# A change to a kernel

A Trainium2 kernel in raw Bass. Each change is traced through the code before it is run; then its result is given, and at the end why.

## The inputs

From the reference program:

~~~python
D_MODEL = 1024
BATCH = 1
SEQ = 128
DEPTH = 2
DEC_BATCH = 1
DEC_SEQ = 512
PAST_LEN = 128
GRID_W = 64
HEAD_DIM = 64
N_HEADS = D_MODEL // HEAD_DIM
H_RET = N_HEADS // 2
H_NA = N_HEADS - H_RET
RET_DK = HEAD_DIM
RET_DV = HEAD_DIM
RET_CHUNK = 128
WIN_R = 8
WIN_C = 16
NA_QB = 16
NA_KBW = NA_QB + WIN_C
NA_NCB = GRID_W // NA_QB
MLA_HEADS = N_HEADS
MLA_Q_LORA = 384
MLA_KV_LORA = 256
MLA_NOPE = 64
MLA_ROPE = 32
MLA_V = 64
MLA_SCALE = (MLA_NOPE + MLA_ROPE) ** -0.5
ROPE_BASE = 10000.0
D_FF = 4 * D_MODEL
Q_BLOCK = 128
N_A_LAYERS = (DEPTH + 1) // 2
N_C_LAYERS = DEPTH // 2
EPS = 1e-6
NEG_INF = -1e30
AC_IN = 2 * H_RET * RET_DK + 2 * H_RET * RET_DV + 3 * H_NA * HEAD_DIM
AC_OUT = H_RET * RET_DV + H_NA * HEAD_DIM
C_IN = MLA_Q_LORA + MLA_KV_LORA + MLA_ROPE
kernel_name = 'hybrid_retention_na_mla_flow_step'
~~~

The reference program's inputs, by name, type and shape:

~~~text
x_prompt: float32 [1, 128, 1024]
x_sample: float32 [1, 512, 1024]
state_ret_fwd: float32 [1, 1, 8, 64, 64]
state_ret_bwd: float32 [1, 1, 8, 64, 64]
cache_na_k: float32 [1, 1, 8, 128, 64]
cache_na_v: float32 [1, 1, 8, 128, 64]
cache_mla_ckv: float32 [1, 1, 128, 256]
cache_mla_kpe: float32 [1, 1, 128, 32]
c: float32 [1, 1024]
c_ctx: float32 [1024]
w_ada: float32 [2, 1024, 6144]
b_ada: float32 [2, 6144]
norm_gains: float32 [2, 4, 1024]
w_mlp_in: float32 [2, 1024, 4096]
w_mlp_out: float32 [2, 4096, 1024]
w_in_ac: float32 [1, 1024, 3584]
w_out_ac: float32 [1, 1024, 1024]
ret_decay_fwd: float32 [1, 8]
ret_decay_bwd: float32 [1, 8]
na_rpb: float32 [1, 8, 15, 31]
w_in_c: float32 [1, 1024, 672]
mla_q_norm: float32 [1, 384]
mla_kv_norm: float32 [1, 256]
w_uq: float32 [1, 384, 1536]
w_uk: float32 [1, 256, 1024]
w_uv: float32 [1, 256, 1024]
w_out_c: float32 [1, 1024, 1024]
~~~

## The kernel

This version passes the check below. Parts that the changes do not touch are left out, as marked.

~~~python
from contextlib import ExitStack
import concourse.bass as bass
from concourse import mybir
F32 = mybir.dt.float32
F32R = mybir.dt.float32r
ALU = mybir.AluOpType
ACT = mybir.ActivationFunctionType
AX = mybir.AxisListType
P = 128
D = 1024
KD = D // P
TL, TC = 512, 128
T = TL + TC
NP = 128
HALF = T // 2
ROWS, GRID_W = 8, 64
BLK = P // ROWS
NB = TL // P
HD = 64
NH = 8
NH_MLA = 16
KW = 32
NKEY = KW * ROWS
RPB_R, RPB_C = 15, 31
KQ, KKV = 3, 2
ROPE = 32
# ... lines 27 to 30 left out
MLA_SCALE = 96 ** -0.5
# ... lines 32 to 34 left out
PIECE = 1024
SHIFT1, SCALE1, GATE1, SHIFT2, SCALE2, GATE2 = range(6)
A1, G1, A2, G2 = range(4)
ROW_GAIN, ROW_C, ROW_CTX, ROW_QN, ROW_KVN, VROWS = 0, 64, 72, 80, 83, 85
NORMS = (("in0", KD), ("y0a", KD), ("in0m", KD), ("y0m", KD), ("in1", KD), ("cq", KQ), ("ckv", KKV),
         ("y1a", KD), ("in1m", KD), ("y1m", KD))
PIECES = (("ac", 20), ("rv", 4), ("nv", 4), ("out0", 8), ("mlp0", 16 * NCH), ("in_c", 6),
          ("uq", 8), ("uk", 2), ("uv", 2), ("out1", 8), ("mlp1", 16 * NCH))
UNITS = (("ac", 20, "a"), ("out0", 8, "d"), ("mlp0", 16 * NCH, None), ("in_c", 6, "a"), ("uq", 16, "ad"),
# ... lines 44 to 65 left out
PIECE_AT = first_of(PIECES)
UNIT_AT = first_of(UNITS)
EVAC = evacuations()
MOD_NO = {"in0": 0, "in0m": 1, "in1": 2, "in1m": 3}
N_NA = NH * (NB + 1)
N_MLA = NH_MLA * (NB + 1)
ADA_W = 256
N_ADA = 2 * 6 * D // ADA_W
ADA_RING = 3
# ... lines 75 to 81 stand in the diff
    top = ExitStack()
    with top:
        def sem(name):
            return top.enter_context(nc.semaphore(name))
        def sb(name, shape, dt=F32, stack=top):
            return stack.enter_context(nc.sbuf_tensor(name, shape, dt))
        def lay(offset, *rows):
            with ExitStack() as s:
                if offset:
                    sb(f"pad{len(pads)}", [P, offset * 256], stack=s)
                    pads.append(offset)
                return [sb(name, shape, dt, s) for name, shape, dt in rows]
        pads = []
        ps = top.enter_context(nc.psum_tensor("ps", [P, 8, 512], F32))
# ... lines 96 to 101 left out
        ident = sb("ident", [P, P])
        ones = sb("ones", [P, P])
        gnb = sb("gnb", [P, P])
        vecT = sb("vecT", [P, VROWS])
        badaT = sb("badaT", [P, 2, 48])
        mod = sb("mod", [P, 2, 48, 2])
        coef = sb("coef", [P, 2, 4, KD, 2])
        csil, cexp = sb("csil", [P, KD, 2]), sb("cexp", [P, 16])
        dec, lg, kpos, kdec = sb("dec", [P, 16]), sb("lg", [P, 8, 16]), sb("kpos", [P, 2]), sb("kdec", [P, 2, NH])
        rstd = sb("rstd", [P, T])
        rs = sb("rs", [P, 2, 5])
        eps = sb("eps", [P, 1])
        sq = sb("sq", [P, 2, T])
        nt = sb("nt", [P, 2, T])
        stage = sb("stage", [P, STAGE, PIECE])
        w_hi = sb("w_hi", [P, 2, PIECE], F32R)
        w_lo = sb("w_lo", [P, 2, PIECE], F32R)
        xtok, vrow, brow = lay(0, ("xtok", [P, 5, D], F32), ("vrow", [VROWS, P], F32), ("brow", [96, P], F32))
        ada_a, modrow_a = lay(64, ("ada_a", [P, ADA_RING, KD, ADA_W], F32), ("modrow_a", [2, 2, ADA_W], F32))
        ada_b, modrow_b = lay(44, ("ada_b", [P, ADA_RING, KD, ADA_W], F32), ("modrow_b", [2, 2, ADA_W], F32))
        ada_c, modrow_c = lay(112, ("ada_c", [P, ADA_RING, KD, ADA_W], F32), ("modrow_c", [2, 2, ADA_W], F32))
        ada_d, modrow_d = lay(100, ("ada_d", [P, ADA_RING, KD, ADA_W], F32), ("modrow_d", [2, 2, ADA_W], F32))
        oT, kzn, kz, rv, gate, nv, hA_hi, hA_lo = lay(
# ... lines 125 to 140 stand in the diff
        qm, km, vm, ck_hi, ck_lo, kmas, rope, ckn = lay(
            0, ("qm", [P, NH_MLA, T], F32), ("km", [P, NH_MLA, T + NP], F32), ("vm", [P, 6, D], F32),
            ("ck_hi", [P, KKV, T + NP], F32R), ("ck_lo", [P, KKV, T + NP], F32R), ("kmas", [P, T + NP], F32),
            ("rope", [P, TL], F32), ("ckn", [P, KKV, T + NP], F32))
        [cT] = lay(40, ("cT", [P, 6, T], F32))
        pastc, tokc, rt = lay(60, ("pastc", [P, 288], F32), ("tokc", [P, 288], F32), ("rt", [P, 2, TL], F32))
        cq_hi, cq_lo = lay(88, ("cq_hi", [P, KQ, T], F32R), ("cq_lo", [P, KQ, T], F32R))
        pM, pTM, smM = lay(112, ("pM", [P, 3, T], F32), ("pTM", [P, 2, T], F32), ("smM", [P, 3, 3], F32))
        [o6] = lay(40, ("o6", [P, 6, 2 * (T + NP)], F32R))
        [o2] = lay(126, ("o2", [P, 2, 2 * T], F32R))
        [ytok] = lay(0, ("ytok", [P, 5, D], F32))
        const_in, rows_in, x_in = sem("const_in"), sem("rows_in"), sem("x_in")
        ada_in = [sem(f"ada_in{n}") for n in range(ADA_RING)]
        decay_in, dist_in = sem("decay_in"), sem("dist_in")
        w_in = [sem(f"w_in{n}") for n in range(STAGE)]
        ret_in, na_in, na_bias_in, mla_in = sem("ret_in"), sem("na_in"), sem("na_bias_in"), sem("mla_in")
        stored = sem("stored")
        w_hi_done, w_lo_done = sem("w_hi_done"), sem("w_lo_done")
        unit_done, act_evac, dve_evac = sem("unit_done"), sem("act_evac"), sem("dve_evac")
# ... lines 160 to 165 left out
        v_done, v_out = sem("v_done"), sem("v_out")
# ... lines 167 to 170 left out
        g_exp, g_done, gn_mm, gn_cen, gn_sq, gn_var, gn_root, gn_done = [
            sem(n) for n in ("g_exp", "g_done", "gn_mm", "gn_cen", "gn_sq", "gn_var", "gn_root", "gn_done")]
        bias_zero, bm_done, past_t, past_out, nk_t, nk_out, nvs_done = [
            sem(n) for n in ("bias_zero", "bm_done", "past_t", "past_out", "nk_t", "nk_out", "nvs_done")]
# ... lines 175 to 178 left out
        cn_full, cn_hi, cn_lo = sem("cn_full"), sem("cn_hi"), sem("cn_lo")
        pc_t, pc_out, tok_t, tok_out, kmas_done, km_rope, qrope_done, vm_done, vm_out, km_zero, ctx_rope = [
            sem(n) for n in ("pc_t", "pc_out", "tok_t", "tok_out", "kmas_done", "km_rope", "qrope_done", "vm_done",
# ... lines 182 to 185 left out
        class Chain:
            def __init__(self, engine, name):
                self.engine, self.sem, self.n, self.at = engine, sem(name), 0, 0
            def link(self, instruction):
                self.n += 1
                instruction.then_inc(self.sem, 1)
                self.engine.wait_ge(self.sem, self.at + self.n)
        w_ac = i["w_in_ac"][0].rearrange("(k p) m -> p k m", p=P)
        mats = {
# ... lines 195 to 205 left out
        def piece_source(name, j):
# ... lines 207 to 211 left out
                return w_ac[:, 2 * j:2 * j + 2, c:c + 512]
            if name == "in_c":
                return mats[name][:, :, P * j:min(P * (j + 1), 704)]
# ... lines 215 to 221 stand in the diff
                    return mlp_in[layer][:, :, P * (CH * c + j):P * (CH * c + j + 1)]
                return mlp_out[layer][:, CH * c:CH * (c + 1), P * (j - CH):P * (j - CH + 1)]
            return mats[name][:, :, P * j:P * (j + 1)]
# ... lines 225 to 237 left out
        def piece_used(n):
            name = [x for x, k in PIECES if PIECE_AT[x] <= n][-1]
            j = n - PIECE_AT[name]
# ... lines 241 to 249 stand in the diff
        def act_split(act, n, at=0):
            if isinstance(at, int) and n + at >= PIECE_AT["end"]:
                return
            width = piece_width(n)
            act.wait_ge(w_in[n % STAGE], 16 * (n // STAGE + 1) + at * (16 // STAGE))
            if n >= 2:
                used, count = piece_used(n - 2)
                act.wait_ge(used, count + at)
            nc.scalar.activation(w_hi[:, n % 2, 0:width], stage[:, n % STAGE, 0:width], ACT.Copy)\
                .then_inc(w_hi_done, 1)
        def dve_split(dve, n, at=0):
            if isinstance(at, int) and n + at >= PIECE_AT["end"]:
                return
            width = piece_width(n)
            dve.wait_ge(w_hi_done, n + 1 + at)
            nc.vector.tensor_tensor(w_lo[:, n % 2, 0:width], stage[:, n % STAGE, 0:width],
                                    w_hi[:, n % 2, 0:width].bitcast(F32), ALU.subtract).then_inc(w_lo_done, 1)
# ... lines 267 to 278 left out
        o_hi = [x[:, 0:T] for x in o_tiles]
        o_lo = [x[:, T:2 * T] for x in o_tiles]
# ... lines 281 to 289 stand in the diff
        def _(sp):
            def load_piece(name, j):
                n = PIECE_AT[name] + j
                src = piece_source(name, j)
                if n >= STAGE:
                    sp.wait_ge(w_lo_done, n - STAGE + 1)
                dst = stage[:, n % STAGE, 0:piece_width(n)].rearrange("p (k m) -> p k m", k=src.shape[1])
                sp.dma_start(dst, src).then_inc(w_in[n % STAGE], 16)
            def load_pieces(name):
                for j in range(dict(PIECES)[name]):
                    load_piece(name, j)
            def load_mlp(layer):
                first = PIECE_AT[f"mlp{layer}"]
                with sp.Fori(0, NCH) as c:
                    for j in range(2 * CH):
                        n = first + j
                        sp.wait_ge(w_lo_done, n - STAGE + 1 + c * (2 * CH))
# ... lines 307 to 312 left out
            sp.dma_start(ident[:], i["c_ident"]).then_inc(const_in, 16)
# ... lines 314 to 327 left out
            sp.dma_start(xtok[:, NB, :], i["x_prompt"][0]).then_inc(x_in, 16)
            sp.dma_start(kpos[:], i["c_kpos"]).then_inc(decay_in, 16)
            sp.dma_start(dec[:, 0:8], i["ret_decay_fwd"].to_broadcast([P, NH])).then_inc(decay_in, 16)
            sp.dma_start(dec[:, 8:16], i["ret_decay_bwd"].to_broadcast([P, NH])).then_inc(decay_in, 16)
# ... lines 332 to 342 left out
            sp.wait_ge(v_done, 8)
            sp.dma_start(tpos[:], i["c_tpos"]).then_inc(ret_in, 16)
            sp.dma_start(state[0:64], i["state_ret_fwd"][0, 0].rearrange("h k v -> k h v")).then_inc(ret_in, 16)
# ... lines 346 to 351 stand in the diff
            sp.wait_ge(stored, 32)
            sp.wait_ge(ret_out, NH)
# ... lines 354 to 366 stand in the diff
            sp.dma_start(o["new_na_k"][0, 0].rearrange("h t d -> t h d"), nkt[:]).then_inc(stored, 16)
            for j in range(STAGE, 8):
                load_piece("out0", j)
# ... lines 370 to 372 left out
            sp.wait_ge(unit_done, UNIT_AT["in_c"])
            sp.wait_ge(ada_done, ADA_AT["out1"])
            sp.dma_start(pastc[:, 0:256], i["cache_mla_ckv"][0, 0]).then_inc(mla_in, 16)
            sp.dma_start(pastc[:, 256:288], i["cache_mla_kpe"][0, 0]).then_inc(mla_in, 16)
# ... lines 377 to 387 stand in the diff
            for g in range(2):
                sp.wait_ge(y_out, 4 * g + 4)
                cols = slice(512 * g, 512 * (g + 1))
                for r in range(ROWS):
                    dst = o["y_sample"][0, r * GRID_W:(r + 1) * GRID_W, cols].rearrange("(b c) d -> c b d", b=NB)
                    sp.dma_start(dst, ytok[r:P:ROWS, 0:NB, cols]).then_inc(stored, 16)
                sp.dma_start(o["y_prompt"][0, :, cols], ytok[:, NB, cols]).then_inc(stored, 16)
            sp.wait_ge(stored, 16 * 24)
        @block.tensor
        def _(pe):
            mm = nc.tensor.matmul
            def free_pair(g, at=0):
                if g >= 2:
                    a, d = EVAC[g - 2]
                    if a:
                        pe.wait_ge(act_evac, a + at)
                    if d:
                        pe.wait_ge(dve_evac, d + at)
            def unit(g, n, k_tiles, m, x_hi, x_lo, at=0, half_at=0, ready=None, base=0, wide=None):
                wide = wide or m
                pe.wait_ge(w_lo_done, n + 1 + at)
# ... lines 409 to 435 left out
            def spread_root(name):
                no = NORM_NO[name]
                pe.wait_ge(rs_ready, no + 1)
                for b in range(5):
                    last = mm(spread(name)[:, P * b:P * (b + 1)], rs[:, no % 2, b:b + 1].to_broadcast([P, P]),
                              ident[:], start=True, stop=True)
                last.then_inc(rstd_done, 1)
# ... lines 443 to 501 left out
            for part in range(2):
# ... lines 503 to 506 left out
                for j in range(4):
                    n = PIECE_AT["rv"] + 4 * part + j
                    pe.wait_ge(w_lo_done, n + 1)
                    for b in range(5):
                        for kk in range(2):
                            k = 2 * j + kk
                            xh, xl = [x[:, k, P * b:P * (b + 1)] for x in (hA_hi, hA_lo)]
                            wh, wl = [w[:, n % 2, 512 * kk:512 * (kk + 1)] for w in (w_hi, w_lo)]
# ... lines 515 to 658 left out
            def mlp(layer):
                g0, n0 = UNIT_AT[f"mlp{layer}"], PIECE_AT[f"mlp{layer}"]
# ... lines 661 to 676 left out
            g0, n0 = UNIT_AT["in_c"], PIECE_AT["in_c"]
# ... lines 678 to 680 left out
            nc.tensor.transpose(ps[0:ROPE, 7, 0:P], pastc[:, 256:288], ident[:]).then_inc(pc_t, 1)
            for j in range(6):
                unit(g0 + j, n0 + j, KD, P if j < 5 else 64, hM_hi, hM_lo, ready=h_ready("in1") if j == 0 else None)
                if j == 3:
                    pe.wait_ge(pc_out, 1)
                    sum_squares("cq")
# ... lines 687 to 710 stand in the diff
                        mm(out, wl, xh, start=k == 0, stop=False)
# ... lines 712 to 725 stand in the diff
                    mm(out, xl, wh, start=False, stop=False)
                    last = mm(out, xh, wh, start=False, stop=k == KKV - 1)
# ... lines 728 to 733 stand in the diff
                if b < NB:
                    for s in range(2):
                        last = mm(ps[:, 2 * (t % 2) + s, 0:HALF], q, km[:, h, HALF * s:HALF * (s + 1)],
# ... lines 737 to 748 left out
            def mla_values(t):
# ... lines 750 to 754 left out
                for j, kt in enumerate(tiles):
                    last = mm(ps[0:HD, 6 + t % 2, 0:P], vm[:, kt, HD * h:HD * (h + 1)],
                              pTM[:, t % 2, P * j:P * (j + 1)], start=j == 0, stop=j == len(tiles) - 1)
# ... lines 758 to 764 stand in the diff
                    mla_scores(t)
                if 2 <= t < N_MLA + 2:
# ... lines 767 to 774 left out
            pe.wait_ge(dve_evac, EVAC[-1][1])
# ... lines 776 to 784 left out
        def _(act):
# ... lines 786 to 828 left out
            def mod_rows(n):
# ... lines 830 to 833 left out
                f(modrow[:, n % 2, :], ps[0:2, n % 2, 0:ADA_W], ACT.Copy).then_inc(modrow_done, 1)
            act.wait_ge(rows_out, 1)
            f(cexp[:], vecT[:, ROW_C:ROW_C + 16], ACT.Exp, scale=-1.0).then_inc(c_exp, 1)
# ... lines 837 to 850 left out
            for j in range(20):
                act_split(act, j + 1)
                act.wait_ge(unit_done, j + 1)
# ... lines 854 to 861 left out
                elif kind == 3:
                    last = f(two(oT[:, 4 + m, :]), src, ACT.Copy, scale=HD ** -0.5)
                else:
# ... lines 865 to 870 stand in the diff
                    act.wait_ge(decay_arg, 1)
                    f(lg[:, 2, :], lg[:, 1, :], ACT.Ln).then_inc(decay_exp, 1)
                    act.wait_ge(decay_arg, 2)
                    f(kdec[:], kdec[:], ACT.Exp).then_inc(decay_exp, 1)
# ... lines 875 to 878 left out
            def ret_copy(h):
# ... lines 880 to 882 left out
                f(oT[rows, h // 2, TL:T], ps[0:64, 7, 0:P], ACT.Copy).then_inc(ret_out, 1)
            for h in range(NH):
# ... lines 885 to 891 left out
                f(dmat[:, h % 2, :], dmat[:, h % 2, :], ACT.Exp).then_inc(d_exp, 1)
# ... lines 893 to 895 left out
            for h in range(NH):
                act.wait_ge(fin_done, h + 1)
                f(fin[:, h, :], ps[:, 2 + h % 2, 0:HD], ACT.Copy).then_inc(fin_out, 1)
            act.wait_ge(kd_done, NH)
# ... lines 900 to 910 stand in the diff
                s = gn_step(n)
                if s is None:
                    continue
                if s % 2 == 0:
                    act.wait_ge(gn_cen, s // 2 + 1)
                    f(sq[:, 0, :], nt[:, 0, :], ACT.Square).then_inc(gn_sq, 1)
# ... lines 917 to 919 left out
            for m in range(4):
                act.wait_ge(past_t, m + 1)
                f(kzn[0:64, 2 * m, T:T + NP], ps[0:64, m, 0:P], ACT.Copy)
                f(kzn[64:P, 2 * m + 1, T:T + NP], ps[64:P, m, 0:P], ACT.Copy).then_inc(past_out, 1)
            for h in range(NH):
                act.wait_ge(nk_t, h + 1)
                c = HD * (h % 2)
                f(nkt[:, h, :], ps[:, 4 + h % 4, c:c + HD], ACT.Copy).then_inc(nk_out, 1)
            def na_exp(t):
# ... lines 929 to 933 left out
                f(pA[:, e, 0:w], s32[:, t % 2, 0:w], ACT.Exp, bias=smA[:, 1, e:e + 1],
                  accum_out=smA[:, 2, e:e + 1]).then_inc(na_e, 1)
            def na_copy(t):
# ... lines 937 to 940 left out
                f(pTA[:, t % 2, 0:w], ps[:, 2 + t % 2, 0:w], ACT.Copy).then_inc(na_pt, 1)
# ... lines 942 to 946 left out
            def mlp(layer):
                g0, n0 = UNIT_AT[f"mlp{layer}"], PIECE_AT[f"mlp{layer}"]
                base = layer * NCH * CH
                def chunk(c):
                    at, half = c * (2 * CH), c * CH
                    for j in range(2 * CH):
                        act_split(act, n0 + j + 1, at)
                        if j < CH:
# ... lines 955 to 957 left out
                            f(two(r32[:, j % 2, :]), pair(g0 + j), ACT.Relu).then_inc(act_evac, 1)
                            act.wait_ge(act_evac, EVAC[g0][0] + j + half)
# ... lines 960 to 969 left out
            for k in range(KD):
                f(h2_hi[:, k, :], oT[:, k, :], ACT.Copy).then_inc(o_hi_done, 1)
# ... lines 972 to 984 left out
            for k in range(KKV):
                f(ckn[:, k, TL:TL + NP], ps[:, 6, P * k:P * (k + 1)], ACT.Copy)
            act.wait_ge(km_zero, 1)
            f(kmas[96:P, TL:TL + NP], ps[0:ROPE, 7, 0:P], ACT.Copy).then_inc(pc_out, 1)
# ... lines 989 to 994 stand in the diff
                if j < 5:
                    act.wait_ge(act_evac, EVAC[g][0])
                    square("cq" if j < KQ else "ckv", j % KQ, cT[:, j, :])
# ... lines 998 to 1010 stand in the diff
                if h % 2 == 0:
                    act_split(act, PIECE_AT["uq"] + h // 2 + 1)
                act.wait_ge(unit_done, g + 1)
                if h == 0:
# ... lines 1015 to 1023 stand in the diff
            act.wait_ge(qrope_done, NH_MLA)
# ... lines 1025 to 1036 stand in the diff
                act.wait_ge(m_max, t + 1)
                if t >= 3:
                    act.wait_ge(m_t, t - 2)
# ... lines 1040 to 1046 left out
            def mla_copy(t):
                act.wait_ge(m_t, t + 1)
                if t >= 2:
                    act.wait_ge(m_pv, t - 1)
                w = T if t % 5 < NB else TC
                src = ps[:, 4:6, :].rearrange("p n c -> p (n c)")
                f(pTM[:, t % 2, 0:w], src[:, 0:w], ACT.Copy).then_inc(m_pt, 1)
            def head_high(h):
                act.wait_ge(m_out, 5 * (h + 1))
                rows = slice(64 * (h % 2), 64 * (h % 2) + 64)
                f(o_hi[h // 2][rows], qm[rows, h, :], ACT.Copy).then_inc(o_hi_done, 1)
            for t in range(N_MLA + 2):
                if t < N_MLA:
                    mla_exp(t)
                if t >= 2:
# ... lines 1062 to 1077 left out
            for k in range(KD):
                act.wait_ge(y_t, k + 1)
                src = ps[:, 2 * (k % 2):2 * (k % 2) + 2, :].rearrange("p n c -> p (n c)")[:, 0:T]
                f(ytok[:, :, P * k:P * (k + 1)], src.rearrange("p (b f) -> p b f", b=5), ACT.Copy).then_inc(y_out, 1)
        @block.vector
        def _(dve):
            chain = Chain(dve, "dve_chain")
            link = chain.link
            tt, ts, stt = nc.vector.tensor_tensor, nc.vector.tensor_scalar, nc.vector.scalar_tensor_tensor
# ... lines 1087 to 1090 left out
            def spread_ready(name):
                dve.wait_ge(rstd_done, NORM_NO[name] + 1)
                return spread(name)
# ... lines 1094 to 1119 left out
            def mod_columns(n):
# ... lines 1121 to 1128 left out
                if c % 4 == 3 and which is not None:
                    dve.wait_ge(mod_out, n + 1)
                    part = c // 4
                    for g in range(2):
                        gain = vecT[:, ROW_GAIN + 32 * layer + 8 * which:ROW_GAIN + 32 * layer + 8 * which + 8]
# ... lines 1134 to 1169 left out
            ts(w, w, 1e-30, None, ALU.max).then_inc(decay_arg, 1)
# ... lines 1171 to 1186 left out
            for s_ in range(2):
                last = ts(kdec[:, s_, :], out[:, 8 * s_:8 * s_ + 8], kpos[:, s_:s_ + 1], None, ALU.mult)
            last.then_inc(decay_arg, 1)
            back = lg[:, 0, 0:8]
# ... lines 1191 to 1196 stand in the diff
                    for n in range(25, 29):
                        dve_split(dve, n)
                dve.wait_ge(v_done, 4 * part + 4)
# ... lines 1200 to 1208 left out
            for h in range(NH):
# ... lines 1210 to 1224 left out
                for kt in range(5):
                    dve.wait_ge(rs_done, 5 * h + kt + 1)
                    if kt < NB:
                        c = ROWS * (48 - BLK * kt)
                        tt(sd[:, kt, :], ps[:, kt, :], dmat[:, h % 2, c:c + TL], ALU.mult).then_inc(sd_done, 1)
                    else:
                        tt(sd[:, 4, 0:P], ps[:, 6, 0:P], dmat[:, h % 2, 896:1024], ALU.mult).then_inc(sd_done, 1)
            dve.wait_ge(decay_exp, 3)
            for h in range(NH):
# ... lines 1234 to 1237 left out
                for s_ in range(2):
                    last = ts(kd[:, h % 2, HD * s_:HD * (s_ + 1)], ps[:, h % 2, c:c + HD], kdec[:, s_, h:h + 1], None,
                              ALU.mult)
                last.then_inc(kd_done, 1)
# ... lines 1242 to 1253 stand in the diff
                m = s // 2
                if s % 2 == 0:
                    if m:
                        dve.wait_ge(gn_done, m)
                    else:
                        dve.wait_ge(g_done, 4)
                    dve.wait_ge(gn_mm, 2 * m + 1)
                    tt(two(nt[:, 0, :]), two(oT[:, m, :]), ps[:, 4:6, 0:HALF], ALU.subtract).then_inc(gn_cen, 1)
                else:
                    dve.wait_ge(gn_mm, 2 * m + 2)
                    ts(two(rstd[:]), ps[:, 6:8, 0:HALF], EPS, None, ALU.add).then_inc(gn_var, 1)
# ... lines 1265 to 1267 left out
                    tt(oT[:, m, :], nt[:, 0, :], gate[:, m, :], ALU.mult).then_inc(gn_done, 1)
# ... lines 1269 to 1274 left out
            def na_rowmax(t):
# ... lines 1276 to 1278 left out
                if t % 10 < 8:
                    dve.wait_ge(bm_done, n + 1)
                    add = bm[:, n % 2, :]
                else:
                    add = bm[:, 0, NKEY:NKEY + NP]
# ... lines 1284 to 1314 left out
            def mlp(layer):
                g0, n0 = UNIT_AT[f"mlp{layer}"], PIECE_AT[f"mlp{layer}"]
                base = layer * NCH * CH
                dve.wait_ge(y_zero, layer + 1)
                def chunk(c):
                    at, half = c * (2 * CH), c * CH
                    for j in range(2 * CH):
# ... lines 1322 to 1330 left out
                        else:
                            dve.wait_ge(unit_done, g0 + j + 1 + at)
                            y = two(yT[:, j - CH, :])
                            tt(y, y, pair(g0 + j), ALU.add).then_inc(dve_evac, 1)
# ... lines 1335 to 1354 left out
            for k in range(KQ):
                if k >= 2:
                    dve.wait_ge(cn_lo, k - 1)
                link(tt(nt[:, k % 2, :], cT[:, k, :], rstd_q, ALU.mult))
# ... lines 1359 to 1379 stand in the diff
                    dve.wait_ge(qrope_done, h)
                for s_, (a, b) in enumerate(((0, HALF), (HALF, TL))):
# ... lines 1382 to 1385 left out
                dve.wait_ge(dve_evac, EVAC[g][1])
                tt(qm[64:96, h, 0:TL], rt[64:96, 0, :], rt[64:96, 1, :], ALU.add).then_inc(qrope_done, 1)
            dve_split(dve, PIECE_AT["uk"] + 1)
            dve_split(dve, PIECE_AT["uv"])
            dve_split(dve, PIECE_AT["uv"] + 1)
            for j in range(12):
# ... lines 1392 to 1398 stand in the diff
                dve.wait_ge(m_s, t + 1)
                if t >= 2:
# ... lines 1401 to 1404 left out
            def mla_norm(t):
# ... lines 1406 to 1408 left out
                ts(pM[:, e, 0:w], pM[:, e, 0:w], smM[:, 2, e:e + 1], None, ALU.mult).then_inc(m_p, 1)
            def mla_store(t):
# ... lines 1411 to 1413 left out
                nc.vector.tensor_copy(qm[rows, h, P * b:P * (b + 1)], ps[0:64, 6 + t % 2, 0:P]).then_inc(m_out, 1)
# ... lines 1415 to 1427 left out
        def _(pool):
# ... lines 1429 to 1433 left out
            nc.gpsimd.memset(gnb[0:64, 0:64], 1.0 / HD).then_inc(filled, 1)
            nc.gpsimd.memset(gnb[64:P, 64:P], 1.0 / HD).then_inc(filled, 1)
# ... lines 1436 to 1439 left out
            def add_squares(name):
                for k in range(1, NORM_K[name] - 1):
# ... lines 1442 to 1444 left out
                    sub(rstd[:], rstd[:], sq[:, k % 2, :], ALU.add).then_inc(added, 1)
            add_squares("in0")
            def low_parts(name, hi, lo):
                for k in range(KD):
# ... lines 1449 to 1459 stand in the diff
                m, b, h = n // 8, n % 8 // 2, 2 * (n // 8) + n % 2
                if n >= 2:
                    pool.wait_ge(na_max, 10 * ((n - 2) // 8) + (n - 2) % 8 + 1)
                u = (16, 8, 8, 0)[b]
                sub(bm[:, n % 2, 0:NKEY].rearrange("p (c r) -> p c r", r=ROWS),
                    bias[:, h, :, u:u + KW].rearrange("p r c -> p c r"),
                    mask[:, b, :].rearrange("p (c r) -> p c r", r=ROWS), ALU.add).then_inc(bm_done, 1)
# ... lines 1467 to 1479 left out
            nc.gpsimd.memset(kmas[64:P, :], 0.0).then_inc(km_zero, 1)
            pool.wait_ge(km_zero, 1)
            add_squares("cq")
            for k in range(KQ):
                pool.wait_ge(cn_hi, k + 1)
                sub(cq_lo[:, k, :], nt[:, k % 2, :], cq_hi[:, k, :].bitcast(F32), ALU.subtract).then_inc(cn_lo, 1)
            for k in range(KKV):
                pool.wait_ge(cn_hi, KQ + k + 1)
                sub(ck_lo[:, k, :], ckn[:, k, :], ck_hi[:, k, :].bitcast(F32), ALU.subtract).then_inc(cn_lo, 1)
            pool.wait_ge(cn_lo, KQ + KKV)
# ... lines 1490 to 1520 left out
def shape_constants():
# ... lines 1522 to 1531 left out
    tpos = np.broadcast_to(np.stack([time + 1, TL - time]), (P, 2, TL)).astype(np.float32)
    kpos = np.stack([P - 1 - part, part], axis=1).astype(np.float32)
    mask = np.zeros((P, NB, KW, ROWS), np.float32)
# ... lines 1535 to 1547 left out
    rope = np.concatenate([cos, sin, cos * MLA_SCALE, sin * MLA_SCALE]).astype(np.float32)
# ... lines 1549 to 1571 left out
~~~

## The check

Each version is built for the chip and then run in the instruction-level simulator with its race detector on. The run must end, and the outputs must be finite and agree with the reference within bounds. A version can fail by a data race, a semaphore race, a deadlock, NaN or inf, wrong values, a read of memory that it has not written, or a refusal by the build. The simulator fills memory that was never written with NaN and refuses most reads of bytes that still belong to an earlier tile.

## Change 1, to the kernel above

~~~diff
--- before.py
+++ after.py
@@ -75,7 +75,8 @@
 ADA_PARTS = (("start", 13), ("group", 14), ("out0", 7), ("mlp0", 7), ("out1", 7))
 ADA_AT = first_of(ADA_PARTS)
 ADA_SPLIT = ADA_AT["group"]
-GN_FIRST = 4
+GN_FIRST = 1
+GATE_AT = (12, 14, 16, 18)
 FIRST_KEY = (0, 64, 192, 256)
 SPAN = ((0, TL), (TL, T))
 def build(nc, i, o):
@@ -125,16 +126,18 @@
             0, ("oT", [P, KD, T], F32), ("kzn", [P, NH, T + NP], F32), ("kz", [P, NH, T], F32),
             ("rv", [P, 5, 512], F32), ("gate", [P, 4, T], F32), ("nv", [P, 5, 512], F32),
             ("hA_hi", [P, KD, T], F32R), ("hA_lo", [P, KD, T], F32R))
-        dmat, tpos, edec, qE, sd, state, kd, fin = lay(
-            94, ("dmat", [P, 2, 1024], F32), ("tpos", [P, 2, TL], F32),
-            ("edec", [P, 2, TL], F32), ("qE", [P, 2, TL], F32), ("sd", [P, 5, 512], F32),
+        dmat, tpos, sd, state, kd, fin = lay(
+            94, ("dmat", [P, 2, 1024], F32), ("tpos", [P, 2, TL], F32), ("sd", [P, 5, 512], F32),
             ("state", [P, NH, HD], F32), ("kd", [P, 2, P], F32), ("fin", [P, NH, HD], F32))
+        edec, qE = sq[:, :, 0:TL], nt[:, :, 0:TL]
         [dist] = lay(134, ("dist", [P, 1024], F32))
-        bias, mask, bm, kpast, vpast, s32, pA, pTA, smA, nkt, nvs = lay(
-            94, ("bias", [P, NH, ROWS, 48], F32), ("mask", [P, NB, NKEY], F32), ("bm", [P, 2, NKEY + NP], F32),
-            ("kpast", [P, NH, HD], F32), ("vpast", [P, NH, HD], F32), ("s32", [P, 2, 384], F32),
+        mask, bm, kpast, vpast, pA, pTA, smA, nkt, nvs = lay(
+            94, ("mask", [P, NB, NKEY], F32), ("bm", [P, 2, NKEY + NP], F32),
+            ("kpast", [P, NH, HD], F32), ("vpast", [P, NH, HD], F32),
             ("pA", [P, 3, 384], F32), ("pTA", [P, 2, 384], F32), ("smA", [P, 4, 3], F32),
             ("nkt", [P, NH, HD], F32), ("nvs", [P, 3, 512], F32))
+        [bias] = lay(121, ("bias", [P, NH, ROWS, 48], F32))
+        s32 = sq[:, :, 0:384]
         hM_hi, hM_lo, h2_hi, h2_lo, yT, r32, s2 = lay(
             0, ("hM_hi", [P, KD, T], F32R), ("hM_lo", [P, KD, T], F32R), ("h2_hi", [P, CH, T], F32R),
             ("h2_lo", [P, CH, T], F32R), ("yT", [P, KD, T], F32), ("r32", [P, 2, T], F32), ("s2", [P, 2, T], F32))
@@ -215,7 +218,7 @@
             if name == "uq":
                 return mats[name][:, :, 2 * P * j:2 * P * (j + 1)]
             if name in ("uk", "uv"):
-                return mats[name][:, j:j + 1, :]
+                return mats[name][:, :, 512 * j:512 * (j + 1)]
             if name.startswith("mlp"):
                 layer, c, j = int(name[3]), j // 16, j % 16
                 if j < CH:
@@ -241,9 +244,9 @@
             if name in ("rv", "nv"):
                 return v_done, j + 1 + 4 * (name == "nv")
             if name == "uv":
-                return vm_done, 12
+                return vm_done, 6 * (j + 1)
             if name == "uk":
-                return unit_done, UNIT_AT["uk"] + 8
+                return unit_done, UNIT_AT["uk"] + 4 * (j + 1)
             if name == "uq":
                 return unit_done, UNIT_AT["uq"] + 2 * j + 2
             return unit_done, UNIT_AT[name] + j + 1
@@ -281,9 +284,6 @@
         def gn_step(n):
             s = n - ADA_SPLIT - GN_FIRST
             return s if 0 <= s < 8 else None
-        def gate_step(n):
-            m = n - ADA_SPLIT
-            return m if m < 4 else None
         block = top.enter_context(nc.Block())
         grid = lambda x: x.rearrange("(r c) d -> c r d", c=GRID_W)
         @block.sync
@@ -346,6 +346,13 @@
             sp.dma_start(state[64:P], i["state_ret_bwd"][0, 0].rearrange("h k v -> k h v")).then_inc(ret_in, 16)
             for j in range(STAGE):
                 load_piece("out0", j)
+            sp.wait_ge(bias_zero, 1)
+            rpb = i["na_rpb"]
+            for c in range(BLK):
+                for r in range(ROWS):
+                    q = ROWS * c + r
+                    sp.dma_start(bias[q:q + 1, :, :, c + 1:c + 1 + RPB_C],
+                                 rpb[0:1, :, ROWS - 1 - r:2 * ROWS - 1 - r, :]).then_inc(na_bias_in, 16)
             sp.wait_ge(fin_out, NH)
             sp.dma_start(o["new_ret_fwd"][0, 0].rearrange("h k v -> k h v"), fin[0:64]).then_inc(stored, 16)
             sp.dma_start(o["new_ret_bwd"][0, 0].rearrange("h k v -> k h v"), fin[64:P]).then_inc(stored, 16)
@@ -354,13 +361,6 @@
             sp.dma_start(mask[:], i["c_mask"]).then_inc(na_in, 16)
             sp.dma_start(kpast[:], i["cache_na_k"][0, 0].rearrange("h t d -> t h d")).then_inc(na_in, 16)
             sp.dma_start(vpast[:], i["cache_na_v"][0, 0].rearrange("h t d -> t h d")).then_inc(na_in, 16)
-            sp.wait_ge(bias_zero, 1)
-            rpb = i["na_rpb"]
-            for c in range(BLK):
-                for r in range(ROWS):
-                    q = ROWS * c + r
-                    sp.dma_start(bias[q:q + 1, :, :, c + 1:c + 1 + RPB_C],
-                                 rpb[0:1, :, ROWS - 1 - r:2 * ROWS - 1 - r, :]).then_inc(na_bias_in, 16)
             sp.dma_start(o["new_na_v"][0, 0].rearrange("h t d -> t h d"),
                          nv[:, NB, :].rearrange("p (h d) -> p h d", h=NH)).then_inc(stored, 16)
             sp.wait_ge(nk_out, NH)
@@ -377,11 +377,14 @@
             sp.dma_start(rope[:], i["c_rope"]).then_inc(mla_in, 16)
             for j in range(STAGE, 6):
                 load_piece("in_c", j)
-            load_pieces("uq")
-            load_pieces("uk")
+            for j in range(6):
+                load_piece("uq", j)
             sp.wait_ge(tok_out, 1)
             sp.dma_start(o["new_mla_ckv"][0, 0], tokc[:, 0:256]).then_inc(stored, 16)
             sp.dma_start(o["new_mla_kpe"][0, 0], tokc[:, 256:288]).then_inc(stored, 16)
+            for j in range(6, 8):
+                load_piece("uq", j)
+            load_pieces("uk")
             load_pieces("uv")
             load_pieces("out1")
             load_mlp(1)
@@ -687,24 +690,26 @@
                 if j == 4:
                     spread_root("cq")
             sum_squares("ckv")
-            spread_root("ckv")
             g0, n0 = UNIT_AT["uq"], PIECE_AT["uq"]
             for h in range(NH_MLA):
                 ready = (lambda k: pe.wait_ge(cn_lo, k + 1)) if h == 0 else None
                 unit(g0 + h, n0 + h // 2, KQ, P, cq_hi, cq_lo, ready=ready, base=P * (h % 2), wide=2 * P)
-            pe.wait_ge(cn_lo, KQ + KKV)
-            pe.wait_ge(pc_out, 1)
-            for k in range(KKV):
-                nc.tensor.transpose(ps[:, 6, P * k:P * (k + 1)], ckn[:, k, TL + NP:T + NP], ident[:])
-            nc.tensor.transpose(ps[:, 7, 0:ROPE], cT[0:ROPE, 5, TL:T], ident[0:ROPE, 0:ROPE]).then_inc(tok_t, 1)
-            pe.wait_ge(tok_out, 1)
+                if h == 1:
+                    spread_root("ckv")
+                if h == 6:
+                    pe.wait_ge(cn_lo, KQ + KKV)
+                    for k in range(KKV):
+                        nc.tensor.transpose(ps[:, 6, P * k:P * (k + 1)], ckn[:, k, TL + NP:T + NP], ident[:])
+                    nc.tensor.transpose(ps[:, 7, 0:ROPE], cT[0:ROPE, 5, TL:T], ident[0:ROPE, 0:ROPE])\
+                        .then_inc(tok_t, 1)
             g0, n0 = UNIT_AT["uk"], PIECE_AT["uk"]
-            pe.wait_ge(w_lo_done, n0 + 2)
             for m in range(8):
-                g = g0 + m
+                g, n = g0 + m, n0 + m // 4
+                pe.wait_ge(w_lo_done, n + 1)
                 free_pair(g)
                 for k in range(KKV):
-                    wh, wl = [w[:, (n0 + k) % 2, P * m:P * (m + 1)] for w in (w_hi, w_lo)]
+                    c = 512 * k + P * (m % 4)
+                    wh, wl = [w[:, n % 2, c:c + P] for w in (w_hi, w_lo)]
                     for s in range(2):
                         out = ps[:, 2 * (g % 2) + s, 0:384]
                         xh, xl = [x[:, k, 384 * s:384 * (s + 1)] for x in (ck_hi, ck_lo)]
@@ -712,14 +717,15 @@
                         mm(out, wh, xl, start=False, stop=False)
                         last = mm(out, wh, xh, start=False, stop=k == KKV - 1)
                 last.then_inc(unit_done, 1)
-            n0 = PIECE_AT["uv"]
-            pe.wait_ge(w_lo_done, n0 + 2)
+            pe.wait_ge(tok_out, 1)
             for j in range(12):
-                b, s = j // 2, j % 2
+                s, b = j // 6, j % 6
+                n = PIECE_AT["uv"] + s
+                pe.wait_ge(w_lo_done, n + 1)
                 if j >= 4:
                     pe.wait_ge(vm_out, j - 3)
                 for k in range(KKV):
-                    wh, wl = [w[:, (n0 + k) % 2, 512 * s:512 * (s + 1)] for w in (w_hi, w_lo)]
+                    wh, wl = [w[:, n % 2, 512 * k:512 * (k + 1)] for w in (w_hi, w_lo)]
                     xh, xl = [x[:, k, P * b:P * (b + 1)] for x in (ck_hi, ck_lo)]
                     out = ps[:, 4 + j % 4, :]
                     mm(out, xh, wl, start=k == 0, stop=False)
@@ -728,6 +734,8 @@
                 last.then_inc(vm_done, 1)
             def mla_scores(t):
                 h, b = t // 5, t % 5
+                if b == 0:
+                    pe.wait_ge(kmas_done, h + 1)
                 if t >= 2:
                     pe.wait_ge(m_e, t - 1)
                 q = qm[:, h, P * b:P * (b + 1)]
@@ -758,7 +766,6 @@
                 last.then_inc(m_pv, 1)
             pe.wait_ge(act_evac, EVAC[UNIT_AT["uk"] + 7][0])
             pe.wait_ge(vm_out, 12)
-            pe.wait_ge(kmas_done, NH_MLA)
             pe.wait_ge(ctx_rope, 1)
             for t in range(N_MLA + 3):
                 if t < N_MLA:
@@ -865,6 +872,12 @@
                     f(two(kzn[0:64, 2 * m, 0:T]), pair(j, slice(0, 64)), ACT.Copy)
                     last = f(two(kzn[64:P, 2 * m + 1, 0:T]), pair(j, slice(64, P)), ACT.Copy)
                 last.then_inc(act_evac, 1)
+                if j in GATE_AT:
+                    m = GATE_AT.index(j)
+                    act.wait_ge(act_evac, EVAC[8 + m][0])
+                    if m >= 2:
+                        act.wait_ge(g_done, m - 1)
+                    f(nt[:, m % 2, :], gate[:, m, :], ACT.Exp, scale=-1.0).then_inc(g_exp, 1)
                 if j == 8:
                     act.wait_ge(decay_in, 16 * 3)
                     f(lg[:, 0, :], dec[:], ACT.Exp, scale=LN2).then_inc(decay_exp, 1)
@@ -900,11 +913,6 @@
             for n in range(ADA_SPLIT, ADA_SPLIT + ADA_RING):
                 load_ada(nc.scalar, n)
             for n in range(ADA_SPLIT, ADA_AT["out0"]):
-                m = gate_step(n)
-                if m is not None:
-                    if m >= 2:
-                        act.wait_ge(g_done, m - 1)
-                    f(nt[:, m % 2, :], gate[:, m, :], ACT.Exp, scale=-1.0).then_inc(g_exp, 1)
                 mod_rows(n)
                 if n + ADA_RING < ADA_AT["out0"]:
                     load_ada(nc.scalar, n + ADA_RING)
@@ -989,6 +997,10 @@
             for j in range(6):
                 g, n = UNIT_AT["in_c"] + j, PIECE_AT["in_c"] + j
                 act_split(act, n + 1)
+                if j == 5:
+                    for k in range(KQ):
+                        act.wait_ge(cn_full, k + 1)
+                        f(cq_hi[:, k, :], nt[:, k % 2, :], ACT.Copy).then_inc(cn_hi, 1)
                 act.wait_ge(unit_done, g + 1)
                 m = P if j < 5 else 64
                 f(two(cT[0:m, j, :]), pair(g, slice(0, m)), ACT.Copy).then_inc(act_evac, 1)
@@ -998,13 +1010,6 @@
                 if j == KQ:
                     square_root("cq", KQ * P)
             square_root("ckv", KKV * P)
-            for k in range(KQ):
-                act.wait_ge(cn_full, k + 1)
-                f(cq_hi[:, k, :], nt[:, k % 2, :], ACT.Copy).then_inc(cn_hi, 1)
-            act.wait_ge(pc_out, 1)
-            for k in range(KKV):
-                act.wait_ge(cn_full, KQ + k + 1)
-                f(ck_hi[:, k, :], ckn[:, k, :], ACT.Copy).then_inc(cn_hi, 1)
             f(kmas[96:P, TL + NP:T + NP], cT[0:ROPE, 5, TL:T], ACT.Copy).then_inc(km_rope, 1)
             for h in range(NH_MLA):
                 g = UNIT_AT["uq"] + h
@@ -1015,9 +1020,15 @@
                     act.wait_ge(cn_lo, KQ)
                 f(two(qm[0:64, h, :]), pair(g, slice(0, 64)), ACT.Copy, scale=MLA_SCALE)
                 f(two(qm[96:P, h, :]), pair(g, slice(64, 96)), ACT.Copy, scale=MLA_SCALE).then_inc(act_evac, 1)
-            act.wait_ge(tok_t, 1)
-            f(tokc[:, 0:256], ps[:, 6, 0:256], ACT.Copy)
-            f(tokc[:, 256:288], ps[:, 7, 0:ROPE], ACT.Copy).then_inc(tok_out, 1)
+                if h == 1:
+                    act.wait_ge(pc_out, 1)
+                    for k in range(KKV):
+                        act.wait_ge(cn_full, KQ + k + 1)
+                        f(ck_hi[:, k, :], ckn[:, k, :], ACT.Copy).then_inc(cn_hi, 1)
+                if h == 7:
+                    act.wait_ge(tok_t, 1)
+                    f(tokc[:, 0:256], ps[:, 6, 0:256], ACT.Copy)
+                    f(tokc[:, 256:288], ps[:, 7, 0:ROPE], ACT.Copy).then_inc(tok_out, 1)
             act_split(act, PIECE_AT["uk"] + 1)
             act.wait_ge(tok_out, 1)
             act.wait_ge(stored, 16 * 6)
@@ -1025,12 +1036,13 @@
             act.wait_ge(km_rope, 2)
             for m in range(8):
                 g = UNIT_AT["uk"] + m
+                if m == 4:
+                    act_split(act, PIECE_AT["uv"])
                 act.wait_ge(unit_done, g + 1)
                 for s in range(2):
                     src = ps[64 * s:64 * s + 64, 2 * (g % 2):2 * (g % 2) + 2, 0:384]
                     last = f(km[0:64, 2 * m + s, :].rearrange("p (n c) -> p n c", n=2), src, ACT.Copy)
                 last.then_inc(act_evac, 1)
-            act_split(act, PIECE_AT["uv"])
             act_split(act, PIECE_AT["uv"] + 1)
             act.wait_ge(vm_done, 12)
             def mla_exp(t):
@@ -1191,6 +1203,12 @@
             link(ts(back, out[:, 8:16], -1.0, None, ALU.mult))
             for n in range(10, 24):
                 dve_split(dve, n)
+                if n - 2 in GATE_AT:
+                    m = GATE_AT.index(n - 2)
+                    dve.wait_ge(g_exp, m + 1)
+                    link(ts(nt[:, m % 2, :], nt[:, m % 2, :], 1.0, None, ALU.add))
+                    link(nc.vector.reciprocal(nt[:, m % 2, :], nt[:, m % 2, :]))
+                    tt(gate[:, m, :], gate[:, m, :], nt[:, m % 2, :], ALU.mult).then_inc(g_done, 1)
             dve_split(dve, 24)
             for part in range(2):
                 if part:
@@ -1242,12 +1260,6 @@
             for n in range(ADA_SPLIT, ADA_AT["out0"]):
                 if n > ADA_SPLIT:
                     mod_columns(n - 1)
-                m = gate_step(n)
-                if m is not None:
-                    dve.wait_ge(g_exp, m + 1)
-                    link(ts(nt[:, m % 2, :], nt[:, m % 2, :], 1.0, None, ALU.add))
-                    link(nc.vector.reciprocal(nt[:, m % 2, :], nt[:, m % 2, :]))
-                    tt(gate[:, m, :], gate[:, m, :], nt[:, m % 2, :], ALU.mult).then_inc(g_done, 1)
                 s = gn_step(n)
                 if s is None:
                     continue
@@ -1359,21 +1371,25 @@
                 ts(nt[:, k % 2, :], nt[:, k % 2, :], vecT[:, ROW_QN + k:ROW_QN + k + 1], None, ALU.mult)\
                     .then_inc(cn_full, 1)
             root("ckv")
-            rstd_kv = spread_ready("ckv")
-            dve.wait_ge(cn_lo, KQ)
-            dve.wait_ge(pc_out, 1)
-            for k in range(KKV):
-                link(tt(nt[:, k, :], cT[:, KQ + k, :], rstd_kv, ALU.mult))
-                gain = vecT[:, ROW_KVN + k:ROW_KVN + k + 1]
-                ts(ckn[:, k, 0:TL], nt[:, k, 0:TL], gain, None, ALU.mult)
-                ts(ckn[:, k, TL + NP:T + NP], nt[:, k, TL:T], gain, None, ALU.mult).then_inc(cn_full, 1)
-            dve.wait_ge(act_evac, EVAC[UNIT_AT["in_c"] + 5][0])
-            tt(rt[0:ROPE, 0, :], cT[0:ROPE, 5, 0:TL], rope[0:ROPE, :], ALU.mult)
-            link(tt(rt[0:ROPE, 1, :], cT[ROPE:64, 5, 0:TL], rope[ROPE:64, :], ALU.mult))
-            tt(kmas[64:96, 0:TL], rt[0:ROPE, 0, :], rt[0:ROPE, 1, :], ALU.add).then_inc(km_rope, 1)
+            dve_split(dve, PIECE_AT["uq"] + 1)
+            def key_latents():
+                rstd_kv = spread_ready("ckv")
+                dve.wait_ge(cn_lo, KQ)
+                dve.wait_ge(pc_out, 1)
+                for k in range(KKV):
+                    link(tt(nt[:, k, :], cT[:, KQ + k, :], rstd_kv, ALU.mult))
+                    gain = vecT[:, ROW_KVN + k:ROW_KVN + k + 1]
+                    ts(ckn[:, k, 0:TL], nt[:, k, 0:TL], gain, None, ALU.mult)
+                    ts(ckn[:, k, TL + NP:T + NP], nt[:, k, TL:T], gain, None, ALU.mult).then_inc(cn_full, 1)
+                dve.wait_ge(act_evac, EVAC[UNIT_AT["in_c"] + 5][0])
+                tt(rt[0:ROPE, 0, :], cT[0:ROPE, 5, 0:TL], rope[0:ROPE, :], ALU.mult)
+                link(tt(rt[0:ROPE, 1, :], cT[ROPE:64, 5, 0:TL], rope[ROPE:64, :], ALU.mult))
+                tt(kmas[64:96, 0:TL], rt[0:ROPE, 0, :], rt[0:ROPE, 1, :], ALU.add).then_inc(km_rope, 1)
             for h in range(NH_MLA):
                 g = UNIT_AT["uq"] + h
-                if h % 2 == 0:
+                if h == 2:
+                    key_latents()
+                if h and h % 2 == 0:
                     dve_split(dve, PIECE_AT["uq"] + h // 2 + 1)
                 dve.wait_ge(act_evac, EVAC[g][0])
                 if h:
@@ -1392,7 +1408,7 @@
                 dve.wait_ge(vm_done, j + 1)
                 if j == 0:
                     dve.wait_ge(unit_done, UNIT_AT["uq"] + NH_MLA)
-                nc.vector.tensor_copy(vm[:, j // 2, 512 * (j % 2):512 * (j % 2 + 1)], ps[:, 4 + j % 4, :])\
+                nc.vector.tensor_copy(vm[:, j % 6, 512 * (j // 6):512 * (j // 6 + 1)], ps[:, 4 + j % 4, :])\
                     .then_inc(vm_out, 1)
             def mla_rowmax(t):
                 e, b2 = t % 3, 2 * (t % 2)
@@ -1449,11 +1465,13 @@
                     pool.wait_ge(h_hi_done, KD * MOD_NO[name] + k + 1)
                     sub(lo[:, k, :], nt[:, k % 2, :], hi[:, k, :].bitcast(F32), ALU.subtract).then_inc(h_lo_done, 1)
             low_parts("in0", hA_hi, hA_lo)
+            pool.wait_ge(v_done, 8)
+            nc.gpsimd.memset(bias[:], 0.0).then_inc(bias_zero, 1)
             pool.wait_ge(stored, 32)
             pool.wait_ge(ret_out, NH)
             pool.wait_ge(fin_out, NH)
-            nc.gpsimd.memset(bm[:], 0.0)
-            nc.gpsimd.memset(bias[:], 0.0).then_inc(bias_zero, 1)
+            nc.gpsimd.memset(bm[:], 0.0).then_inc(bias_zero, 1)
+            pool.wait_ge(bias_zero, 2)
             pool.wait_ge(na_in, 16 * 3)
             pool.wait_ge(na_bias_in, 16 * BLK * ROWS)
             for n in range(8 * 4):
~~~

### Trace

1. The diff, hunk by hunk:
- `GN_FIRST` goes 4 to 1. The gate steps move from the ADA loop into the `ac` loop through `GATE_AT` (`nt`, `gate`, `g_exp`, `g_done`).
- `edec` and `qE` become views of `sq` and `nt`; `s32` becomes a view of `sq`. `bias` moves to offset 121 and the rest of its group is packed from 94.
- `uk` and `uv` pieces are cut by columns, with new `piece_used` counts.
- SP issues the bias DMAs earlier, and the `tokc` stores between `uq` pieces 5 and 6.
- PE: `spread_root("ckv")` goes to h = 1, the tok transposes to h = 6, and the `tok_out` wait to before `uv`. The `uk` and `uv` loops are re-indexed. The `kmas_done` wait becomes per head.
- ACT: `cq_hi` at j = 5, `ck_hi` at h = 1, `tokc` at h = 7, the `uv` split at m = 4.
- DVE: gates in the split loop, `key_latents()` at h = 2, `vm` indexed by `j % 6` and `j // 6`.
- Pool: the `bias` memset follows `v_done` 8; the `bm` memset makes `bias_zero` 2.

2. Gates. ACT at j = 12 has waited `unit_done` 13, so unit 0, which read the `in0` parts, is over and `nt` is free. Does the handshake lock? DVE takes gate m after `dve_split` 14, 16, 18, 20. Split 14 needs ACT's split at j = 13, after the exp at j = 12. ACT at j = 16 needs `g_done` 1, which DVE gives after split 14; at j = 18 it needs `g_done` 2, given after split 16. Each precedes its waiter, so there is no cycle. Gate m is evacuated at unit 8 + m, and `EVAC[8 + m][0]` is waited.

3. Layout in KiB, one offset unit being 1 KiB. `dmat` 94-102, `tpos` 102-106, `sd` 106-116, `state` 116-118, `kd` 118-119, `fin` 119-121. `bias` is 8·8·48·4 = 12288 bytes, 121-133; `dist` starts at 134. `hA_lo` is 114-134, so `bias` lies on it. `pool.wait_ge(v_done, 8)` comes after the last reader of `hA_lo` and closes that.
The NA group: `mask` 94-98, `bm` to 101, `kpast` 103, `vpast` 105, `pA` 109.5, `pTA` 112.5, `smA` 48 bytes, `nkt` about 114.55, `nvs` about 120.55. It ends below 121. `nvs` now overlaps `fin`, which the first two stores read. The writer of `nvs` is left out, so its wait on `stored` cannot be checked.

4. `bias_zero`. Could SP's wait for 1 be met by the `bm` memset? The bias memset comes first, and the pool then waits `stored` 32, which SP issues only after its bias DMAs. The wait can be met only by the bias memset. `pool.wait_ge(bias_zero, 2)` precedes the first use of `bm`, and the first `bm_done` follows it.

5. Views. `gn_cen` overwrites `nt[:, 0, :]` after `gn_mm`, and PE reaches that after the retention matmuls that read `qE`; matmuls complete in program order. ACT's `Square` into `sq` follows `gn_cen`. The writers of `edec` and `qE` are left out. `GN_FIRST` = 1 shifts PE steps that are also left out.

6. `uk` and `uv` pieces. Two K tiles by 512 columns is 1024 elements, one `PIECE`. `uk` m = 0 reads column 0 of piece 0, m = 3 column 384, m = 4 column 0 of piece 1, m = 7 column 384. The used counts are 4 and 8. `uv` j = 0, 5, 6, 11 give (s, b) = (0,0), (0,5), (1,0), (1,5), and `vm` is indexed the same way. ACT splits `uv` 0 at m = 4 after `unit_done` uk + 4. Counts agree.

7. MLA order. ACT at j = 5 needs `cn_full` 3. That needs PE's `spread_root("cq")` after unit 4, and `cn_lo` 1 from the pool after the first `cn_hi`. Neither needs `in_c` unit 5 in the printed lines.
At h = 1 ACT increments `act_evac`, then waits `cn_full` 4 and 5. DVE finishes h = 0 and 1 with those evacuations, then enters `key_latents()`, whose `spread_root("ckv")` PE issues after unit 1. `dve_split` of `uq` 1 now precedes the loop, so nothing is missed.
Does DVE read `rope` at h = 0 without its former `pc_out` wait? `spread_ready("cq")` came from PE after `pe.wait_ge(pc_out, 1)`, so that wait is inherited. The exact `mla_in` count is left out.

8. Tok path. PE after h = 6 waits `cn_lo` 5, so banks 6 and 7 are free of the `ckv` reads. ACT copies at h = 7. The `uq` and `uk` units use banks 0-3. PE waits `tok_out` before `uv` takes banks 4-7. SP holds `uq` 6 and 7 until `tok_out`, but units 0-7 need only pieces 0-3 and ACT's split at h = 6 needs piece 4, so there is no deadlock. `stored` reaches 96 with six stores, as waited.

9. `kmas_done`. The removed line is `pe.wait_ge(kmas_done, NH_MLA)`; in its place, at b = 0, is `pe.wait_ge(kmas_done, h + 1)`. Head h needs its own `km` rows, so the read of `km` is covered. What else did the full wait protect?
Offsets: `qm` 0-40, `km` 40-88, `vm` 88-112, `ck_hi` 112-118, `ck_lo` 118-124, `kmas` 124-127. The second group starts at 112: `pM` is 7680 bytes to 119.5, `pTM` 5120 bytes to 124.5, and `smM` sits at 124.5. So the end of `pTM` covers `kmas` columns 0-127, and the 36 bytes of `smM` begin at column 128.

10. Who reads `kmas`, and until when? No printed ACT or DVE line gives `kmas_done`. It counts to 16, one per head, and the remaining place is the pool section after `pool.wait_ge(cn_lo, KQ + KKV)`. These are reads of `kmas` rows 64-127 into `km`.
After `kmas_done` 1, PE may issue t = 0. `mla_rowmax(0)` on DVE then works toward `smM`, and `mla_copy(0)` on ACT writes `pTM[:, 0, :]`. The later `mla_copy(1)` writes `pTM[:, 1, :]`, 2560 bytes from 122 to 124.5, over `kmas` columns 0-127 on all partitions. Both t = 0 and t = 1 belong to head 0, so PE has asked only for `kmas_done` 1. Pool reads for heads 1-15 may be outstanding.

11. Does another wait order them? `act_evac` of `uk` 7 and `vm_out` 12 come from ACT and DVE, and no printed wait there names `kmas_done`. `ctx_rope` is the only candidate: if the pool gave it after the last copy, it would cover all sixteen. Its line is left out. ACT and DVE wait only on `m_*` counts in the printed softmax lines. The engines run independently, as the Trainium skill's architecture page states, and unsynced access to the same memory is a hazard.

12. Weighing. The split, gate, bank and semaphore counts close. The strongest fault is the shared bytes of `kmas` with `pTM` and `smM`, whose only printed guard was the wait for all heads. The unseen `nvs` over `fin` is a second, weaker possibility. The forecast is a data race in the first head of MLA, with doubt left by the unseen place of `ctx_rope`.

Verdict before the run: it fails with a data race (chance of passing: 33 in 100).

### Result

The version failed with a data race.

~~~text
RaceCondition: Single-core race (core 0)
READ(cT) without proper synchronization with prior op WRITE(cT) which is Activation instruction #523, but this READ is only synchronized with Activation instructions through #520.
Prior Instruction I-9597 : ACT Activation wait:S[unit_done]>=98 out=[dt.float32@cT_set+3200:[[3840, 64], [1, 640]]] in=[dt.float32@ps_set+1024:[[4096, 64], [512, 2], [1, 320]], 0, 1, 0] func=ActivationFunctionType.Copy  update:S[act_evac]++1
Current Instruction I-9601 : ACT Activation out=[dt.float32@kmas_set+74368:[[768, 32], [1, 128]]] in=[dt.float32@cT_set+3712:[[3840, 32], [1, 128]], 0, 1, 0] func=ActivationFunctionType.Copy  update:S[km_rope]++1
~~~

## Trying a fix

The message names one engine twice: the Copy to `kmas` reads `cT`, whose writer, ACT #523 (`unit_done` >= 98), is the evacuation of the last `in_c` unit; the read is synchronized only through #520. Formerly the `cq_hi` copies followed that evacuation. Their `cn_hi` led to the pool's `cn_lo`, to DVE's `cn_wait` on `KQ`, and back through `cn_full` 4 and 5, which ACT awaited before `kmas`. The change puts the `cq_hi` copies at `j == 5` ahead of the evacuation and the `ck_hi` waits after h = 1, so nothing returns #523's completion. A repair must wait for its own `act_evac` count before the read. Placed there, it leaves the moved copies alone. DVE's read of row 5 has this wait already; PE's transposes follow the later `cn_hi`.

~~~diff
--- before.py
+++ after.py
@@ -1011,4 +1011,5 @@
                     square_root("cq", KQ * P)
             square_root("ckv", KKV * P)
+            act.wait_ge(act_evac, EVAC[UNIT_AT["in_c"] + 5][0])
             f(kmas[96:P, TL + NP:T + NP], cT[0:ROPE, 5, TL:T], ACT.Copy).then_inc(km_rope, 1)
             for h in range(NH_MLA):
~~~

The wait uses the count DVE already uses for the same `cT` row, and the increment precedes it in ACT's program, so it closes this race without a deadlock. The hidden risk is the one in steps 9 to 11: `pTM` and `smM` share bytes with `kmas`, and the per-head `kmas_done` wait may admit their writers before the last reads. Whether `ctx_rope` covers those reads rests on a left-out line, so a second race is about as likely as a pass. Chance of passing: 45 in 100.

The patched version failed with a data race.

~~~text
RaceCondition: Single-core race (core 0)
WRITE(smM) without proper synchronization with prior op READ(kmas) which is Pool instruction #133, but this WRITE is only synchronized with Pool instructions through #118.
Prior Instruction I-13980 :  PL TensorCopy out=[dt.float32@km_set+797952:[[12288, 64], [1, 768]]] in=[dt.float32@kmas_set+49152:[[768, 64], [1, 768]]]  update:S[kmas_done]++1
Current Instruction I-12532 : DVE TensorReduce wait:S[m_s]>=1 out=[dt.float32@smM_set:[[9, 128], [1, 1]]] in=[dt.float32@ps_set:[[4096, 128], [512, 2], [1, 320]]] op=AluOpType.max axis=AxisListType.XY negate=True  update:S[m_max]++1
~~~

### A second try, on top of the first

The first fault is gone, and another that it hid now shows, the one foreseen in steps 9 to 11. Pool #133, a copy from `kmas` into `km`, is the prior read; DVE's `smM` write waits for `m_s` 1 and is synchronized with Pool only through #118. Only the first of sixteen head copies is covered, so `ctx_rope` does not cover the rest. `smM` begins at 112 + 7.5 + 5 = 124.5 KiB, inside `kmas` at 124 to 127; the end of `pTM` covers 124 to 124.5, and `o2` at 126 to 136 the tail. `pe.wait_ge(kmas_done, h + 1)` set it off. A repair must count all sixteen reads before the first score. Doing so there guards all three overlaps.

~~~diff
--- before.py
+++ after.py
@@ -735,6 +735,6 @@
             def mla_scores(t):
                 h, b = t // 5, t % 5
-                if b == 0:
-                    pe.wait_ge(kmas_done, h + 1)
+                if t == 0:
+                    pe.wait_ge(kmas_done, NH_MLA)
                 if t >= 2:
                     pe.wait_ge(m_e, t - 1)
~~~

PE now gives `m_s` 1 only after all sixteen `kmas_done` increments, so the writers of `smM`, `pTM` and `o2`, which follow PE's counts, come after every read of `kmas`. The same total was awaited at nearly this place in the passing kernel, so a deadlock is unlikely. The per-head start is given up, because the shared bytes forbid it; the other moves stay. A third hidden fault, in left-out MLA lines, is the remaining risk. Chance of passing: 86 in 100.

The patched version passed the check.

The pass confirms that both reported races are gone. The patch cures them; it gives up the per-head start and was not run on a chip. The first cause's "`cn_wait`" does not exist: DVE's line is `dve.wait_ge(cn_lo, KQ)`. "A repair must wait for its own `act_evac` count before the read" is too strong: a wait that leads back to the completion of a later ACT compute instruction serves too, as the `cn_full` waits did. "A repair must count all sixteen reads before the first score" is too strong: `smM` and `pTM` could be kept off `kmas`, with ACT waiting for `kmas_done` 16 before `head_high(12)`. The lines that build `o_tiles` are left out.

## Why change 1 failed

Queue order on ACT does not order a read after an earlier write; an awaited increment of the write, or of a later ACT compute instruction, does. The Trainium skill's VectorE page gives measured stale same-engine reads, a ScalarE accumulator case among them. Harm on a chip is unclear here.

For shared bytes, every write to the new tensor has to follow the old tensor's last use, read or write, of the same bytes. `pe.wait_ge(kmas_done, NH_MLA)` gave that.

The trace in hindsight. The forecast named the right kind of failure, but the first message was about ACT reading its own write of `cT`. Step 7 followed the moved `cq_hi` and `ck_hi` waits for deadlock only and did not ask what they had ordered for the `kmas` copy left behind. Step 12's race in the first head of MLA is real, but it was hidden: the first run stopped earlier, on ACT before its `uq` loop. With that mended, the second run bore out steps 9 to 11: `smM` may be written by the first row maximum while the pool still reads `kmas`, and `ctx_rope` does not cover those reads. Step 9 missed that `o2`, at 126 to 136, also lies on the end of `kmas`. The patched version's pass shows no race of `nvs` with `fin`.

To carry over. When a block with waits is moved past an instruction on the same engine, list what each removed wait had ordered for the instructions left behind, including that engine's own earlier writes, and check that a loop's conditional wait covers its last trip. When a wait for a full count is split up, look for every tensor that shares the bytes it guarded.
